# A change to a kernel

A Trainium2 kernel in raw Bass. Each change is traced through the code before it is run; then its result is given, and at the end why.

## The inputs

From the reference program:

~~~python
D_MODEL = 1024
BATCH = 1
SEQ = 256
DEPTH = 2
N_EVEN = (DEPTH + 1) // 2
N_ODD = DEPTH // 2
HEAD_DIM = 64
ATT_HEADS = 8
ATT_WIDTH = ATT_HEADS * HEAD_DIM
DILATED_BRANCHES = ((128, 1), (512, 4), (2048, 16))
ATT_QBLOCK = 64
ROPE_THETA = 10000.0
SGU_GROUPS = 8
SGU_DIM = 64
SGU_WIDTH = SGU_GROUPS * SGU_DIM
SGU_CHUNK = 128
IN_WIDTH = 3 * ATT_WIDTH + 2 * SGU_WIDTH
MIX_WIDTH = ATT_WIDTH + SGU_WIDTH
S5_GROUP = 16
S5_GROUPS = D_MODEL // S5_GROUP
S5_STATE = 64
PEER_HEADS = 8
PEER_QDIM = 256
PEER_HALF = PEER_QDIM // 2
PEER_NKEYS = 128
PEER_EXPERTS = PEER_NKEYS * PEER_NKEYS
PEER_TOPK = 16
PEER_TBLOCK = 128
RMS_EPS = 1e-6
LN_EPS = 1e-5
kernel_name = 'hybrid_dilated_sgu_s5_peer'
_drawn_inputs = setup_inputs
def setup_inputs(seed: int = 0) -> dict:
    key = jax.random.key(seed)
    ks = iter(jax.random.split(key, 32))
    def nrm(shape, scale):
        return scale * jax.random.normal(next(ks), shape, jnp.float32)
    n = jnp.arange(S5_STATE, dtype=jnp.float32)
    return {
        'x': nrm((BATCH, SEQ, D_MODEL), 1.0),
        'norm_mix_g': 1.0 + nrm((DEPTH, D_MODEL), 0.02),
        'norm_ffn_g': 1.0 + nrm((DEPTH, D_MODEL), 0.02),
        'final_norm_g': 1.0 + nrm((D_MODEL,), 0.02),
        'mix_w_in': nrm((N_EVEN, D_MODEL, IN_WIDTH), D_MODEL ** -0.5),
        'sgu_norm_g': 1.0 + nrm((N_EVEN, SGU_GROUPS, SGU_DIM), 0.02),
        'sgu_w': nrm((N_EVEN, SGU_GROUPS, SGU_CHUNK, SGU_CHUNK), SGU_CHUNK ** -0.5),
        'sgu_b': 1.0 + nrm((N_EVEN, SGU_GROUPS, SGU_CHUNK), 0.02),
        'mix_w_out': nrm((N_EVEN, MIX_WIDTH, D_MODEL), MIX_WIDTH ** -0.5),
        's5_lambda_re': -0.5 + nrm((N_ODD, S5_GROUPS, S5_STATE), 0.01),
        's5_lambda_im': math.pi * n + nrm((N_ODD, S5_GROUPS, S5_STATE), 0.01),
        's5_b_re': nrm((N_ODD, S5_GROUPS, S5_STATE, S5_GROUP), (2 * S5_GROUP) ** -0.5),
        's5_b_im': nrm((N_ODD, S5_GROUPS, S5_STATE, S5_GROUP), (2 * S5_GROUP) ** -0.5),
        's5_c_re': nrm((N_ODD, S5_GROUPS, S5_GROUP, S5_STATE), S5_STATE ** -0.5),
        's5_c_im': nrm((N_ODD, S5_GROUPS, S5_GROUP, S5_STATE), S5_STATE ** -0.5),
        's5_d': nrm((N_ODD, D_MODEL), 1.0),
        's5_log_step': jax.random.uniform(next(ks), (N_ODD, S5_GROUPS), jnp.float32,
                                          minval=math.log(1e-3), maxval=math.log(1e-1)),
        'glu_w': nrm((N_ODD, D_MODEL, D_MODEL), D_MODEL ** -0.5),
        'glu_b': nrm((N_ODD, D_MODEL), 0.01),
        'peer_wq': nrm((DEPTH, D_MODEL, PEER_HEADS * PEER_QDIM), D_MODEL ** -0.5),
        'peer_subkeys': nrm((DEPTH, 2, PEER_NKEYS, PEER_HALF), PEER_HALF ** -0.5),
        'peer_u': nrm((DEPTH, PEER_EXPERTS, D_MODEL), D_MODEL ** -0.5),
        'peer_v': nrm((DEPTH, PEER_EXPERTS, D_MODEL), PEER_HEADS ** -0.5),
    }
def setup_inputs(seed=0):
    import zlib
    import numpy as np
    out = dict(_drawn_inputs(seed))
    spreads = {}
    factors = {'final_norm_g': 27.582,
     'sgu_norm_g': 8.797,
     's5_lambda_re': 200.0,
     'glu_b': 32.29,
     'sgu_b': 2.926,
     's5_lambda_im': 31.84,
     's5_b_re': 38.728,
     's5_b_im': 38.32,
     's5_c_re': 41.056,
     's5_c_im': 39.984,
     's5_log_step': 36.016,
     'norm_ffn_g': 2.69}
    for name, (base, spread) in spreads.items():
        noise = np.random.default_rng([zlib.crc32(name.encode()), seed]).standard_normal(out[name].shape)
        drawn = base * np.exp(spread * noise) if base else spread * noise
        out[name] = __import__('jax').numpy.asarray(drawn.astype(out[name].dtype))
    for name, factor in factors.items():
        out[name] = (out[name] * factor).astype(out[name].dtype)
    return out
~~~

## The kernel

This version passes the check below. Parts that the changes do not touch are left out, as marked.

~~~python
import math
from contextlib import ExitStack
import concourse.bass as bass
from concourse import mybir
ALU = mybir.AluOpType
ACT = mybir.ActivationFunctionType
AX = mybir.AxisListType
F32 = mybir.dt.float32
U32 = mybir.dt.uint32
P = 128
SEQ = 256
D = 1024
T = SEQ // P
KC = D // P
HEADS, HD = 8, 64
AW = HEADS * HD
BANK = 512
# ... lines 18 to 26 stand in the diff
RMS_EPS, LN_EPS = 1e-6, 1e-5
SCALE = HD ** -0.5
LOWEST = -3.0e38
ROUND = 12582912.0
TWO_PI_HI = 6.28125
TWO_PI_LO = 2 * math.pi - 6.28125
# ... lines 33 to 41 stand in the diff
GLU_USE = [12, 18]
Q_USE = {(0, 0): 2, (0, 1): 3, (0, 2): 4, (0, 3): 7, (1, 3): 8, (1, 0): 9, (1, 1): 10, (1, 2): 11,
# ... lines 44 to 62 stand in the diff
        work[n + slot // TOPK].setdefault(slot % TOPK, []).extend(stages)
    def query(n, slot, phase, b):
        at(n, slot, ("q_mm", phase, b, 0, 3))
        at(n, slot + 1, ("q_mm", phase, b, 3, 6))
        at(n, slot + 2, ("q_mm", phase, b, 6, 8))
        at(n, slot + 3, ("q_in", phase, b))
        at(n, slot + 4, ("q_turn", phase, b))
        at(n, slot + 6, ("q_copy", phase, b))
# ... lines 71 to 82 stand in the diff
        at(n, slot + 2, (name, *which, 6, 8))
# ... lines 84 to 92 stand in the diff
    at(1, 3, ("sgu_norm", 1))
    at(1, 4, ("sgu_mm", 1))
    at(1, 5, ("sgu_gate", 1))
    attention(1, 6, 1)
# ... lines 97 to 104 stand in the diff
    at(3, 7, ("w_sum", 1, 1))
    norm(3, 8, 3)
    query(3, 14, 0, 3)
# ... lines 108 to 114 left out
    for t in range(T):
# ... lines 116 to 121 left out
        for c in range(KC):
            slot = 11 + 10 * c
# ... lines 124 to 143 left out
        for b in range(4):
            query(g, 103 + 6 * b, 2 + t, b)
    at(24, 2, ("y_sum", 6))
    norm(24, 3, 8)
    return work
WORK = between()
LAST = [("y_sum", 7), ("norm_sq", 9), ("norm_ms", 9), ("norm_sd", 9), ("norm_h", 9)]
C_ID, C_CNT, C_NEG, C_COS, C_SIN, C_NSIN, C_IOTA, C_TIME, C_HPI, C_ONE = 0, 128, 512, 896, 960, 1024, 1088, 1104, 1232, 1233
C_ALL = 1361
def trunk(nc, x_in, vecs, cols_in, cst_in, w_in, sgu_g, sgu_wT, sgu_bT, w_out, s5_par, s5_b, s5_c, glu_w, wq, skT, uv_tab,
          out):
    with ExitStack() as ctx:
        def sb(name, shape, dt=F32):
            return ctx.enter_context(nc.sbuf_tensor(name, shape, dt))
        def sem(name):
            return ctx.enter_context(nc.semaphore(name))
        x = sb("x", [P, T, D])
        h = sb("h", [P, T, D])
# ... lines 162 to 169 stand in the diff
        ncs, gsum, grec = ([tiny[:, 8 + 2 * i + e:9 + 2 * i + e] for e in range(2)] for i in range(3))
        sq_warm = tiny[:, 14:15]
        rings = sb("rings", [P, 8 * 2 * D])
        wst = sb("wst", [P, 2, KC, BANK])
        mem = sb("mem", [P, 9472])
        dgs = sb("dgs", [P, KC * BANK])
        scr = sb("scr", [P, 2048])
        sgw = sb("sgw", [P, D])
        ps = ctx.enter_context(nc.psum_tensor("ps", [P, 8, BANK], F32))
        def four(bank):
            return ps[:, bank, :].rearrange("p (a s) -> p a s", a=4)
# ... lines 181 to 183 left out
        cos_t = cst[:, C_COS:C_COS + 64].rearrange("p (t k) -> p t k", t=T)
        sin_t = cst[:, C_SIN:C_SIN + 64].rearrange("p (t k) -> p t k", t=T)
        nsin_t = cst[:, C_NSIN:C_NSIN + 64].rearrange("p (t k) -> p t k", t=T)
        iota16 = cst[:, C_IOTA:C_IOTA + 16]
# ... lines 188 to 195 stand in the diff
        def part(start, size, pattern="p (a s) -> p a s", **dims):
            ap = mem[:, start:start + size]
            return ap.rearrange(pattern, **dims) if dims else ap
        akT, aqT = part(0, 1024, a=4), part(1024, 1024, a=4)
        vv, zu, zg = (part(2048 + 1024 * i, 1024, a=T) for i in range(3))
        E = [part(5120 + BANK * i, BANK) for i in range(2)]
        PT = [part(6144 + BANK * i, BANK) for i in range(2)]
        sg_tmp, sg_gain = (part(7168 + BANK * i, BANK) for i in range(2))
        rot_a, rot_b = (part(8448 + BANK * i, BANK) for i in range(2))
# ... lines 205 to 215 stand in the diff
        top = sb("top", [P, 2, TOPK])
        top_i = sb("top_i", [P, 2, TOPK], U32)
        top_f = sb("top_f", [P, 2, TOPK])
        pos_i = sb("pos_i", [P, TOPK], U32)
# ... lines 220 to 241 left out
        ld_x = [sem(f"ld_x{t}") for t in range(T)]
        ld_id, ld_win0b, ld_cst, ld_sgu, ld_sk, ld_s5, ld_c, ld_b, st_out = (
            sem(n) for n in ("ld_id", "ld_win0b", "ld_cst", "ld_sgu", "ld_sk", "ld_s5", "ld_c", "ld_b", "st_out"))
        ld_win = [sem(f"ld_win{n}") for n in range(5)]
# ... lines 246 to 252 stand in the diff
         p_done, pT_done, pT_act, sp_done, o_done, mix_done, mT_done, mT_act, mT_dve) = (sem(n) for n in (
             "z_done", "z_dve", "z_act", "sgm_ok", "qkT_done", "qT_act", "kT_dve", "lnv_done", "lsd_done", "g_done",
             "sc_done", "nm_done", "ex_done", "p_done", "pT_done", "pT_act", "sp_done", "o_done", "mix_done",
             "mT_done", "mT_act", "mT_dve"))
        (qs_act, qt_done, qt_dve, s_done, s_act, idx_ok, cs_ok, exp_ok, share_ok, dot_ok, v_done, diag_ok) = (
            sem(n) for n in ("qs_act", "qt_done", "qt_dve", "s_done", "s_act", "idx_ok", "cs_ok", "exp_ok",
                             "share_ok", "dot_ok", "v_done", "diag_ok"))
        (dt_ok, th_ok, dec_ok, thr_ok, cs5_ok, n_ok, csn_ok, b_ok, bT_done, bT_act, whole_ok, frac_ok, tab_ok, xs_done,
         w_ok, d_ok, cz_zero, cz_ok, yc_done, g_ok, gT_done, sig_ok) = (
             sem(n) for n in (
# ... lines 263 to 268 left out
        def bc(ap, dims):
            at = dims.index(None)
            for _ in range(at):
                ap = ap.unsqueeze(1)
# ... lines 273 to 278 stand in the diff
            c = 2 * (b if p == 0 else (b + 1) % 4)
            return slice(c, c + 2)
        def z_evacs(zi, on_dve):
            return sum((n < 2) == on_dve for _, n in Z_ORDER[:zi])
        @block.sync
        def _(sp):
            def load_vec(v):
                if v:
                    sp.wait_ge(h_done, 2 * v)
                r = VEC_ROW[v]
                sp.dma_start(vec[:, :], vecs[r:r + 1, :].to_broadcast([P, D])).then_inc(ld_vec, 16)
            def load_row(t):
                sp.wait_ge(tab_ok, KC * (t + 1))
                sp.dma_start(glu_row, vecs[6:7, :]).then_inc(ld_row, 16)
# ... lines 293 to 305 left out
            def load_win(n, k0=0, k1=KC):
                sem_ = ld_win0b if k0 else ld_win[n]
                sp.dma_start(win[n][:, k0:k1, :], w_v[:, k0:k1, n * BANK:(n + 1) * BANK]).then_inc(sem_, 16)
            sp.dma_start(x[:, 0, :], x_in[0:P, :]).then_inc(ld_x[0], 16)
            sp.dma_start(ident, cst_in[:, C_ID:C_ID + P]).then_inc(ld_id, 16)
            sp.dma_start(cols[:, :], cols_in).then_inc(ld_col, 16)
# ... lines 312 to 314 left out
            sp.dma_start(cst[:, P:], cst_in[:, P:]).then_inc(ld_cst, 16)
            sp.dma_start(x[:, 1, :], x_in[P:2 * P, :]).then_inc(ld_x[1], 16)
# ... lines 317 to 319 left out
            sp.dma_start(sgw[:, :], sgu_wT).then_inc(ld_sgu, 16)
            sp.dma_start(sg_gain, sgu_g.to_broadcast([P, AW])).then_inc(ld_sgu, 16)
            sp.dma_start(sgb[:, :], sgu_bT).then_inc(ld_sgu, 16)
            sp.dma_start(s5p[:, :], s5_par).then_inc(ld_s5, 16)
            load_w(0, 1)
            load_vec(0)
            sp.dma_start(sk[:, :, :, :], skT).then_inc(ld_sk, 16)
            load_w(2, 3, 4, 5, 6)
            sp.wait_ge(sp_done, T)
# ... lines 329 to 334 stand in the diff
            load_w(11, 12)
            load_row(0)
            load_w(13, 14, 15, 16, 17, 18)
# ... lines 338 to 341 left out
            for t in range(T):
                sp.wait_ge(h_done, 5 + t)
                sp.dma_start(out[t * P:(t + 1) * P, :], h[:, t, :]).then_inc(st_out, 16)
            sp.wait_ge(st_out, 16 * T)
        @block.gpsimd
        def _(pool):
# ... lines 348 to 351 left out
            for g in range(GROUPS * TOPK):
# ... lines 353 to 355 left out
                if g < RING and g % 2 == 0:
                    pool.wait_ge(z_done, 6 + g // 2)
                if g >= RING:
                    pool.wait_ge(v_done, g - RING + 1)
                nc.gpsimd.indirect_dma_start(
                    out=ring[g % RING], out_offset=None, in_=uv_tab,
                    in_offset=bass.IndirectOffsetOnAxis(ap=idx[n % 4][:, s:s + 1], axis=0)).then_inc(got[g % RING], 16)
        @block.scalar
        def _(act):
            A = nc.scalar
            def warm():
# ... lines 367 to 373 stand in the diff
                A.activation(h[:, t, :], x[:, t, :], ACT.Square, accum_out=ss[:, t:t + 1]).then_inc(sq_done, 1)
            def norm_sd(m):
                t = NORM_T[m]
# ... lines 377 to 404 stand in the diff
            def s5_dec():
                act.wait_ge(th_ok, 1)
                A.activation(dec, lrdt, ACT.Exp).then_inc(dec_ok, 1)
            def qkT_copy(t):
                act.wait_ge(qkT_done, 2 * t + 1)
                A.activation(aqT[:, :, t * P:(t + 1) * P], four(2), ACT.Copy).then_inc(qT_act, 1)
            def att_exp(a):
                t, units = att_units(a)
                keys = P * (t + 1)
                for i, (h0, nh) in enumerate(units):
                    act.wait_ge(nm_done, 2 * a + i + 1)
                    for j in range(nh):
                        c = 8 * t + h0 + 2 * j
                        e = E[i][:, j * keys:(j + 1) * keys]
                        ins = A.activation(e, e, ACT.Exp, bias=negmax[:, c:c + 1])
                    ins.then_inc(ex_done, 1)
            def att_pT_copy(a):
                for i in range(2):
                    act.wait_ge(pT_done, 2 * a + i + 1)
                    A.activation(PT[i], ps[:, 2 + i, :], ACT.Copy).then_inc(pT_act, 1)
# ... lines 425 to 431 stand in the diff
                k = Q_ORDER.index((p, b))
                act.wait_ge(w_used, Q_USE[p, b] + 1)
# ... lines 434 to 440 stand in the diff
                cols = score_cols(p, b)
                if p > 0:
                    last = cols.stop if p == 1 else PH * (p - 1) + 2 * b + 2
                    act.wait_ge(idx_ok, last)
                A.activation(S[:, cols, :], ps[:, 3, :].rearrange("p (a s) -> p a s", a=2),
                             ACT.Copy).then_inc(s_act, 1)
            def s5_trig():
# ... lines 448 to 451 left out
                A.activation(cs_, ab, ACT.Sin, bias=half_pi, scale=-1.0).then_inc(cs5_ok, 1)
# ... lines 453 to 456 left out
                A.activation(cos_n, cos_n, ACT.Sin, bias=half_pi, scale=-TURN).then_inc(csn_ok, 1)
            def s5_bT_copy():
                for b in range(4):
                    act.wait_ge(bT_done, b + 1)
                    A.activation(bT[:, 4 * b:4 * b + 4, :], four(b), ACT.Copy).then_inc(bT_act, 1)
# ... lines 462 to 468 left out
            def s5_tables(t, c):
# ... lines 470 to 476 left out
                A.activation(tab[ci % 2][:, 0, :, :], tab[ci % 2][:, 0, :, :], ACT.Sin, bias=half_pi,
                             scale=-TURN).then_inc(tab_ok, 1)
# ... lines 479 to 487 left out
            def s5_cmat(t, c):
# ... lines 489 to 494 left out
                for g in range(2):
                    half = slice(64 * g, 64 * g + 64)
                    for v, (r, sign) in enumerate(((0, 1.0), (0, -1.0), (1, -1.0))):
                        A.activation(cmat[ci % 2][half, :, v, 16 * g:16 * g + 16], c_raw[half, r, 4 * c:4 * c + 4, :],
                                     ACT.Copy, scale=sign).then_inc(cz_ok, 1)
                A.activation(one_diag[:, :], ident, ACT.Copy, scale=d_skip[:, c:c + 1]).then_inc(dd_ok, 1)
            def s5_gelu(t, half):
                act.wait_ge(yc_done, KC * t + 4 * (half + 1))
                A.activation(hTs[t][:, 4 * half:4 * half + 4, :], four(4 + 2 * t + half),
                             ACT.Gelu_apprx_tanh).then_inc(g_ok, 1)
            def glu_sig(t, b):
                act.wait_ge(w_used, GLU_USE[t] + b + 1)
                A.activation(gate[:, b * BANK:(b + 1) * BANK], ps[:, 2 + b, :], ACT.Tanh, scale=0.5).then_inc(sig_ok, 1)
            def gate_exp(n):
# ... lines 509 to 511 left out
                A.activation(gexp[n % 2][:, :], cs[n % 2][:, :], ACT.Exp, bias=ncs[n % 2],
                             accum_out=gsum[n % 2]).then_inc(exp_ok, 1)
            def weights(g):
# ... lines 515 to 522 stand in the diff
                A.activation(gel[i][:, every], dots[i][:, every], ACT.Gelu_apprx_tanh)
                act.drain()
                for c in cols:
                    A.activation(wgt[i][:, c], gel[i][:, c], ACT.Copy, scale=share[i][:, c])
                act.drain()
# ... lines 528 to 534 stand in the diff
                for name, *args in stages:
                    if name in stage:
                        stage[name](*args)
# ... lines 538 to 548 left out
        def _(pe):
            PE = nc.tensor
            moved = {}
            def banks_2_3():
                for what in moved:
                    pe.wait_ge(*moved[what])
            def wait_hT(m):
                pe.wait_ge(hT_act, m + 1)
                pe.wait_ge(hT_dve, m + 1)
            def turn(bank, src, done):
                for a in range(4):
                    ins = PE.transpose(ps[:, bank, a * P:(a + 1) * P], src[:, a * P:(a + 1) * P], ident)
                ins.then_inc(done, 1)
            def product(bank, lhs, rhs, done, k0=0, k1=KC, halves=False):
                for k in range(k0, k1):
                    if halves and k == KC // 2:
                        pe.wait_ge(ld_win0b, 16)
                    ins = PE.matmul(ps[:, bank, :], lhs[:, k, :], rhs[:, k, :], start=(k == 0), stop=(k == KC - 1))
                if k1 == KC:
                    ins.then_inc(done, 1)
            def stream(bank, t, use, k0=0, k1=KC):
                w = block_of(use)
# ... lines 571 to 607 stand in the diff
                    pe.wait_ge(pT_act, 2)
                    banks_2_3()
                for w in range(2):
                    turn(2 + w, qk[w], qkT_done)
                moved["q"], moved["k"] = (qT_act, t + 1), (kT_dve, t + 1)
            def att_scores(a):
# ... lines 614 to 617 left out
                for i, (h0, nh) in enumerate(units):
                    for j in range(nh):
                        hd = h0 + 2 * j
                        r = slice(HD * (hd % 2), HD * (hd % 2) + HD)
                        ins = PE.matmul(ps[:, i, j * keys:(j + 1) * keys], aqT[r, hd // 2, t * P:(t + 1) * P],
                                        akT[r, hd // 2, 0:keys], start=True, stop=True)
                    ins.then_inc(sc_done, 1)
            def att_pT(a):
                banks_2_3()
                for i in range(2):
                    pe.wait_ge(p_done, 2 * a + i + 1)
                    turn(2 + i, E[i], pT_done)
# ... lines 630 to 635 stand in the diff
                        hd = h0 + 2 * j
                        for kt in range(t + 1):
                            blk = j * (t + 1) + kt
                            ins = PE.matmul(ps[:, 6, hd * HD:(hd + 1) * HD], PT[i][:, blk * P:(blk + 1) * P],
                                            vv[:, kt, hd * HD:(hd + 1) * HD], start=(kt == 0), stop=(kt == t))
                ins.then_inc(o_done, 1)
# ... lines 642 to 663 stand in the diff
                    wait_hT(Q_NORM[p])
                    banks_2_3()
                stream(2, p % T, Q_USE[p, b], k0, k1)
            def q_turn(p, b):
                k = Q_ORDER.index((p, b))
                banks_2_3()
                pe.wait_ge(qs_act, k + 1)
                turn(3, qs, qt_done)
                moved["qs"] = (qs_act, k + 1)
            def q_score(p, b):
# ... lines 674 to 676 left out
                for a in range(4):
                    ins = PE.matmul(ps[:, 3, a * P:(a + 1) * P], qT[:, a, :], sk[:, p // T, a % 2, :], start=True, stop=True)
                ins.then_inc(s_done, 1)
                moved["scores"] = (s_act, k + 1)
            def s5_bT():
                pe.wait_ge(b_ok, 1)
                banks_2_3()
                for b in range(4):
                    for a in range(4):
                        c, r = (4 * b + a) // 2, a % 2
                        ins = PE.transpose(ps[:, b, a * P:(a + 1) * P],
# ... lines 688 to 690 left out
            def s5_in(t, c):
# ... lines 692 to 698 left out
                for r in range(2):
                    for j in range(4):
                        rows = slice(32 * j, 32 * j + 32)
                        at = 2 * P * (c % 2) + P * r
                        ins = PE.matmul(ps[:, j, at:at + P], bT[rows, 2 * c + r, :], hTs[t][rows, c, :],
                                        start=True, stop=True)
                ins.then_inc(xs_done, 1)
            def s5_out(t, c):
# ... lines 707 to 710 left out
                bank, cols_ = 4 + 2 * t + c // 4, slice(P * (c % 4), P * (c % 4) + P)
# ... lines 712 to 714 left out
                for q, (z_, r, v) in enumerate(terms):
                    for j in range(4):
                        ins = PE.matmul(ps[32 * j:32 * j + 32, bank, cols_], m[:, j, v, :], z_[:, r, j, :],
                                        start=False, stop=(q == 3))
                ins.then_inc(yc_done, 1)
            def gate_T(t, b):
                pe.wait_ge(g_ok, 2 * t + b + 1)
                for a in range(4):
                    ins = PE.transpose(ps[:, b, a * P:(a + 1) * P], hTs[t][:, 4 * b + a, :], ident)
                ins.then_inc(gT_done, 1)
            def glu_mm(t, b, k0, k1):
                pe.wait_ge(g_ok, 2 * t + 1 + (k1 > 4))
# ... lines 727 to 733 left out
                for k in range(k0, k1):
                    ins = PE.matmul(ps[:, 2 + b, :], hTs[t][:, k, :], wst[:, w % 2, k, :], start=False, stop=(k == KC - 1))
                if k1 == KC:
# ... lines 737 to 744 stand in the diff
                    ins = PE.matmul(ps[64 * b:64 * b + 64, 4 + 2 * t + half, :], diag[rows, g % DIAGS, rows],
                                    ring[g % RING][rows, D + b * BANK:D + (b + 1) * BANK],
                                    start=(g % (PH * TOPK) == 0), stop=(g % (PH * TOPK) == PH * TOPK - 1))
                ins.then_inc(v_done, 1)
            stage = dict(norm_T=norm_T, z=z, qk_turn=qk_turn, att_scores=att_scores, att_pT=att_pT, att_o=att_o, sgu_mm=sgu_mm,
                         mix_T=mix_T, w_mm=w_mm, q_mm=q_mm, q_turn=q_turn, q_score=q_score, s5_bT=s5_bT, s5_in=s5_in,
# ... lines 751 to 764 left out
        def _(dve):
            V = nc.vector
            def norm_ms(m):
                t = NORM_T[m]
                dve.wait_ge(sq_done, m + 1)
                V.tensor_scalar(ms[:, t:t + 1], ss[:, t:t + 1], 1.0 / D, RMS_EPS, ALU.mult, ALU.add).then_inc(ms_done, 1)
            def norm_r(m):
                t = NORM_T[m]
# ... lines 773 to 800 stand in the diff
            def z_out(zi):
                t, w = Z_ORDER[zi]
# ... lines 803 to 809 stand in the diff
                V.tensor_tensor(b4[:, :, 0, :], z4[:, :, 1, :], bc(nsin_t[:, t, :], [HEADS, None]), ALU.mult)
                V.tensor_tensor(b4[:, :, 1, :], z4[:, :, 0, :], bc(sin_t[:, t, :], [HEADS, None]), ALU.mult)
# ... lines 812 to 814 left out
                V.tensor_tensor(qk[w], rot_a, rot_b, ALU.add).then_inc(z_dve, 1)
# ... lines 816 to 833 left out
            def qkT_copy(t):
                dve.wait_ge(qkT_done, 2 * t + 2)
                V.tensor_copy(akT[:, :, t * P:(t + 1) * P], four(3)).then_inc(kT_dve, 1)
            def att_max(a):
                t, units = att_units(a)
                for i, (h0, nh) in enumerate(units):
                    cols = slice(8 * t + h0, 8 * t + h0 + 2 * nh - 1, 2)
# ... lines 841 to 846 left out
            def att_den(a):
                t, units = att_units(a)
                for i, (h0, nh) in enumerate(units):
                    cols = slice(8 * t + h0, 8 * t + h0 + 2 * nh - 1, 2)
# ... lines 851 to 855 left out
            def sgu_var(t):
# ... lines 857 to 868 left out
            def sgu_norm(t):
# ... lines 870 to 877 left out
            def sgu_gate(t):
                dve.wait_ge(sp_done, t + 1)
                dve.wait_ge(z_act, 3 + 3 * t)
# ... lines 881 to 887 stand in the diff
                V.reciprocal(rden[:, 8 * t:8 * t + 8], den[:, 8 * t:8 * t + 8])
                dve.drain()
# ... lines 890 to 896 stand in the diff
                dve.wait_ge(w_used, WOUT_USE[t] + b + 1)
                residual(t, b, ps[:, 2 + b, :])
            def q_copy(p, b):
                k = Q_ORDER.index((p, b))
                dve.wait_ge(qt_done, k + 1)
                if k > 0:
                    dve.wait_ge(s_done, k)
                V.tensor_copy(qT, four(3)).then_inc(qt_dve, 1)
            def y_sum(r):
                phase = (2, 4, 6, 7).index(r)
                t = phase % T
                dve.wait_ge(v_done, TOPK * PH * (phase + 1))
                for b in range(2):
                    for half in range(2):
                        xs = x[64 * half:64 * half + 64, t, b * BANK:(b + 1) * BANK]
                        ins = V.tensor_tensor(xs, xs, ps[64 * b:64 * b + 64, 4 + 2 * t + half, :], ALU.add)
                    ins.then_inc(x_done, 1)
            def s5_n():
# ... lines 915 to 924 left out
            def s5_k():
# ... lines 926 to 948 left out
            def s5_scaled(r):
# ... lines 950 to 953 left out
                for g in range(2):
                    half = slice(64 * g, 64 * g + 64)
                    ins = V.tensor_tensor(bs[half, :, r, :, g, :],
# ... lines 957 to 971 left out
            def s5_rot(t, c):
                ci = KC * t + c
                if ci == KC:
                    dve.wait_ge(csn_ok, 1)
                    zr, zi = z_last[:, 0, :], z_last[:, 1, :]
# ... lines 977 to 1001 left out
            def s5_scan(t, c):
                dve.wait_ge(dt5_ok, KC * t + c + 1)
                for r in range(2):
                    w = by_cos[:, r, :, :].rearrange("p j s -> p (j s)")
                    ins = V.tensor_tensor_scan(w, decay.rearrange("p j s -> p (j s)"), w, 0.0, ALU.mult, ALU.add)
# ... lines 1007 to 1078 left out
            def dot_product(g):
                n, s, t = g // TOPK, g % TOPK, g // TOPK // PH % T
                u = ring[g % RING][:, 0:D]
                dve.wait_ge(got[g % RING], 16 * (g // RING + 1))
                V.tensor_tensor_reduce(out=u, in0=u, in1=h[:, t, :], scale=1.0, scalar=0.0, op0=ALU.mult, op1=ALU.add,
# ... lines 1084 to 1090 stand in the diff
                          route_gate=route_gate)
            def run(stages):
                for name, *args in stages:
# ... lines 1094 to 1131 left out
def kernel(x, norm_mix_g, norm_ffn_g, final_norm_g, mix_w_in, sgu_norm_g, sgu_w, sgu_b, mix_w_out, s5_lambda_re,
# ... lines 1133 to 1138 left out
    def states(v):
        v = a(v)
        v = v.reshape((32, 2, 64) + v.shape[2:])
        return v.transpose((1, 2, 0) + tuple(range(3, v.ndim))).reshape((P, 32) + v.shape[3:])
    log_step = np.broadcast_to(a(s5_log_step)[0][:, None], (64, 64))
    data = {
# ... lines 1145 to 1151 stand in the diff
        "sgu_wT": a(sgu_w)[0].transpose(2, 0, 1).reshape(P, 8 * P),
        "sgu_bT": a(sgu_b)[0].T,
        "w_out": a(mix_w_out)[0],
# ... lines 1155 to 1172 left out
~~~

## The check

Each version is built for the chip and then run in the instruction-level simulator with its race detector on. The run must end, and the outputs must be finite and agree with the reference within bounds. A version can fail by a data race, a semaphore race, a deadlock, NaN or inf, wrong values, a read of memory that it has not written, or a refusal by the build. The simulator fills memory that was never written with NaN and refuses most reads of bytes that still belong to an earlier tile.

## Change 1, to the kernel above

~~~diff
--- before.py
+++ after.py
@@ -18,9 +18,9 @@
 PH, NK, TOPK = 8, 128, 16
 EXPERTS = NK * NK
 GROUPS = 2 * T * PH
-RING = 9
+RING = 10
 PACE = 1
-DIAGS = 16
+DIAGS = 8
 ROUTE = {0: "route_keys", 2: "route_pairs", 4: "route_best", 6: "route_index", 8: "route_gate"}
 EXP_AT = 6
 S5_TILES = 32
@@ -33,9 +33,9 @@
 INV_TWO_PI = 1 / (2 * math.pi)
 TURN = 6.2831845
 PI_BELOW = 3.1415925
-NORM_T = [0, 1, 0, 1, 0, 0, 1, 1, 0, 1]
-MIX_NORMS = [0, 1, 4, 6]
-FFN_NORMS = [2, 3, 5, 7, 8, 9]
+NORM_T = [0, 0, 1, 1, 0, 0, 1, 1, 0, 1]
+MIX_NORMS = [0, 2, 4, 6]
+FFN_NORMS = [1, 3, 5, 7, 8, 9]
 FFN_VEC = [0, 0, 1, 1, 2, 2]
 VEC_ROW = [1, 3, 4]
 WOUT_USE = [0, 5]
@@ -44,19 +44,20 @@
          (2, 0): 14, (2, 1): 15, (2, 2): 16, (2, 3): 17, (3, 0): 20, (3, 1): 21, (3, 2): 22, (3, 3): 23}
 SHARED_USE = 8
 Q_ORDER = list(Q_USE)
-Q_NORM = [2, 3, 5, 7]
+Q_NORM = [1, 3, 5, 7]
 Z_ORDER = [(0, 0), (0, 1), (0, 2), (0, 4), (0, 3), (1, 0), (1, 1), (1, 2), (1, 4), (1, 3)]
-PRELUDE = [("norm_T", 0), ("hT_copy", 0), ("norm_sq", 0), ("norm_ms", 0), ("norm_sd", 0), ("norm_r", 0),
+PRELUDE = [("norm_T", 0, 0), ("norm_T", 0, 1), ("hT_copy", 0), ("norm_sq", 0), ("norm_ms", 0), ("norm_sd", 0), ("norm_r", 0),
            ("z", 0, 0, 8), ("z_out", 0), ("z", 1, 0, 8), ("z_out", 1), ("z", 2, 0, 8), ("z_out", 2),
            ("qk_turn", 0), ("qkT_copy", 0), ("att_scores", 0), ("att_max", 0), ("att_exp", 0), ("att_den", 0),
-           ("norm_sq", 1), ("norm_ms", 1), ("norm_sd", 1), ("norm_r", 1), ("z", 3, 0, 8), ("z_out", 3),
-           ("sgu_var", 0), ("sgu_sd", 0), ("sgu_norm", 0), ("z", 4, 0, 8), ("z_out", 4),
-           ("att_pT", 0), ("att_pT_copy", 0), ("att_o", 0), ("norm_T", 1), ("hT_copy", 1), ("sgu_mm", 0), ("sgu_gate", 0),
-           ("z", 5, 0, 3), ("mix", 0), ("mix_T", 0), ("mixT_copy", 0), ("z", 5, 3, 4),
-           ("warm",), ("w_mm", 0, 0, 0, 8), ("w_sum", 0, 0), ("w_mm", 0, 1, 0, 8), ("w_sum", 0, 1), ("z", 5, 4, 8),
-           ("norm_sq", 2), ("norm_ms", 2), ("norm_sd", 2), ("norm_h", 2), ("norm_T", 2), ("hT_copy", 2), ("z_out", 5),
-           ("z", 6, 0, 1), ("q_mm", 0, 0, 0, 8), ("q_in", 0, 0), ("z", 6, 1, 2), ("q_turn", 0, 0), ("q_copy", 0, 0),
-           ("z", 6, 2, 3), ("q_score", 0, 0), ("q_keep", 0, 0), ("z", 6, 3, 8)]
+           ("z", 3, 0, 8), ("z_out", 3), ("sgu_var", 0), ("att_pT", 0), ("att_pT_copy", 0), ("z", 4, 0, 4),
+           ("sgu_sd", 0), ("sgu_norm", 0), ("att_o", 0), ("mix", 0), ("sgu_mm", 0), ("mix_T", 0, 0), ("mixT_act", 0),
+           ("z", 4, 4, 8), ("z_out", 4), ("sgu_gate", 0), ("warm",), ("w_mm", 0, 0, 0, 4), ("mix_T", 0, 1), ("mixT_dve", 0),
+           ("w_mm", 0, 1, 0, 4), ("w_mm", 0, 0, 4, 8), ("w_sum", 0, 0), ("w_mm", 0, 1, 4, 6), ("norm_T", 1, 0),
+           ("w_mm", 0, 1, 6, 8), ("w_sum", 0, 1), ("norm_T", 1, 1), ("hT_copy", 1),
+           ("norm_sq", 1), ("norm_ms", 1), ("norm_sd", 1), ("norm_r", 1), ("norm_T", 2, 0), ("norm_T", 2, 1),
+           ("q_mm", 0, 0, 0, 8), ("hT_copy", 2), ("q_in", 0, 0), ("norm_h", 1), ("z", 5, 0, 1), ("q_turn", 0, 0),
+           ("q_copy", 0, 0), ("z", 5, 1, 2), ("q_score", 0, 0), ("q_keep", 0, 0),
+           ("norm_sq", 2), ("norm_ms", 2), ("norm_sd", 2), ("z", 5, 2, 8), ("z", 6, 0, 8)]
 def between():
     work = {n: {} for n in range(GROUPS)}
     def at(n, slot, *stages):
@@ -71,12 +72,16 @@
         at(n, slot + 7, ("q_score", phase, b))
         at(n, slot + 9, ("q_keep", phase, b))
     def norm(n, slot, m):
-        for i, name in enumerate(("norm_sq", "norm_ms", "norm_sd", "norm_h", "norm_T", "hT_copy")):
-            if m < 8 or i < 4:
-                at(n, slot + i, (name, m))
+        if m < 8:
+            at(n, slot, ("norm_T", m, 0), ("norm_T", m, 1))
+            at(n, slot + 2, ("hT_copy", m))
+        for i, name in enumerate(("norm_sq", "norm_ms", "norm_sd")):
+            at(n, slot + i, (name, m))
+        at(n, slot + 3, ("norm_r", m), ("norm_h", m))
     def mix_norm(n, slot, m):
-        for i, name in enumerate(("norm_sq", "norm_ms", "norm_sd", "norm_r", "norm_d", "norm_T", "hT_copy")):
-            at(n, slot + i, (name, m))
+        for i, names in enumerate((("norm_sq",), ("norm_ms",), ("norm_sd",), ("norm_r",), ("norm_d",), ("norm_T",), ("hT_copy",))):
+            for name in names:
+                at(n, slot + i, *([(name, m, 0), (name, m, 1)] if name == "norm_T" else [(name, m)]))
     def product(n, slot, name, *which):
         at(n, slot, (name, *which, 0, 3))
         at(n, slot + 1, (name, *which, 3, 6))
@@ -84,9 +89,12 @@
     def attention(n, slot, a):
         for i, name in enumerate(("att_scores", "att_max", "att_exp", "att_den", "att_pT", "att_pT_copy", "att_o")):
             at(n, slot + i, (name, a))
-    at(0, 0, ("z_out", 6), ("z", 7, 0, 8), ("z", 8, 0, 8), ("z", 9, 0, 8), ("z_out", 7), ("z_out", 8), ("z_out", 9))
-    at(0, 2, ("qk_turn", 1))
-    at(0, 3, ("qkT_copy", 1))
+    at(0, 0, ("norm_r", 2), ("z_out", 5), ("z", 7, 0, 8))
+    at(0, 1, ("z_out", 6), ("z", 8, 0, 8))
+    at(0, 2, ("z", 9, 0, 4), ("z_out", 7))
+    at(0, 3, ("z", 9, 4, 8), ("qk_turn", 1))
+    at(0, 4, ("z_out", 8))
+    at(0, 5, ("z_out", 9), ("qkT_copy", 1))
     query(0, 6, 0, 1)
     at(1, 1, ("sgu_var", 1))
     at(1, 2, ("sgu_sd", 1))
@@ -97,8 +105,8 @@
     query(1, 13, 0, 2)
     attention(2, 6, 2)
     at(2, 14, ("mix", 1))
-    at(2, 15, ("mix_T", 1))
-    at(3, 0, ("mixT_copy", 1))
+    at(2, 15, ("mix_T", 1, 0), ("mix_T", 1, 1))
+    at(3, 0, ("mixT_act", 1), ("mixT_dve", 1))
     product(3, 1, "w_mm", 1, 0)
     at(3, 4, ("w_sum", 1, 0))
     product(3, 4, "w_mm", 1, 1)
@@ -162,8 +170,9 @@
         hTs = [sb(f"hT{t}", [P, KC, P]) for t in range(T)]
         cst = sb("cst", [P, C_ALL])
         vec = sb("vec", [P, D])
+        dia = sb("dia", [P, DIAGS * P])
         one_diag = sb("one_diag", [P, P])
-        cols = sb("cols", [P, 3 * KC])
+        cols = sb("cols", [P, 5 * KC])
         sk = sb("sk", [P, 2, 2, NK])
         tiny = sb("tiny", [P, 16])
         ss, ms, sd, rstd = (tiny[:, T * i:T * (i + 1)] for i in range(4))
@@ -188,8 +197,8 @@
         time_row = cst[:, C_TIME:C_TIME + P]
         half_pi = cst[:, C_HPI:C_HPI + 1]
         one_row = cst[0:1, C_ONE:C_ONE + P]
-        mix_gain = [cols[:, KC * i:KC * (i + 1)] for i in (0, 0, 1, 1)]
-        d_skip = cols[:, 2 * KC:3 * KC]
+        norm_gain = [cols[:, KC * i:KC * (i + 1)] for i in (0, 1, 0, 1, 2, 3, 2, 3)]
+        d_skip = cols[:, 4 * KC:5 * KC]
         win = [rings[:, 4096 * i:4096 * (i + 1)] for i in range(3)] + [dgs[:, :], rings[:, 12288:16384]]
         win = [w.rearrange("p (k n) -> p k n", k=KC) for w in win]
         qk = [scr[:, 1024 + BANK * w:1536 + BANK * w] for w in range(2)]
@@ -205,11 +214,11 @@
         negmax, den, rden = (sb(n, [P, 16]) for n in ("negmax", "den", "rden"))
         mu, var, lsd, lrs = (sb(n, [P, 8]) for n in ("mu", "var", "lsd", "lrs"))
         sgb = sb("sgb", [P, 8])
-        ring = [rings[:, 2 * D * i:2 * D * (i + 1)] for i in range(8)] + [dgs[:, 2 * D:4 * D]]
+        ring = [rings[:, 2 * D * i:2 * D * (i + 1)] for i in range(8)] + [dgs[:, 2 * D * i:2 * D * (i + 1)] for i in range(2)]
         qs = part(8448, BANK)
         qT = part(8960, BANK, a=4)
         S = scr[:, :].rearrange("p (g k) -> p g k", g=PH)
-        diag = dgs[:, 0:DIAGS * P].rearrange("p (s t) -> p s t", s=DIAGS)
+        diag = dia[:, :].rearrange("p (s t) -> p s t", s=DIAGS)
         cand = sb("cand", [P, 512])
         cand_a, cand_b = cand[:, 0:256], cand[:, 256:512]
         key_b = cand_b.rearrange("p (a k) -> p a k", a=2)
@@ -246,7 +255,7 @@
         ld_w = [sem(f"ld_w{i}") for i in range(2)]
         ld_vec, ld_col, ld_row = sem("ld_vec"), sem("ld_col"), sem("ld_row")
         got = [sem(f"got{b}") for b in range(RING)]
-        r_ok, rd_ok, sn_done, dt5_ok, dd_ok = (sem(n) for n in ("r_ok", "rd_ok", "sn_done", "dt5_ok", "dd_ok"))
+        sg_done, r_ok, rd_ok, sn_done, dt5_ok, dd_ok = (sem(n) for n in ("sg_done", "r_ok", "rd_ok", "sn_done", "dt5_ok", "dd_ok"))
         sq_done, ms_done, sd_done, h_done, nT_done, hT_act, hT_dve, x_done, w_used = (sem(n) for n in (
             "sq_done", "ms_done", "sd_done", "h_done", "nT_done", "hT_act", "hT_dve", "x_done", "w_used"))
         (z_done, z_dve, z_act, sgm_ok, qkT_done, qT_act, kT_dve, lnv_done, lsd_done, g_done, sc_done, nm_done, ex_done,
@@ -273,6 +282,10 @@
             for _ in range(len(dims) - 1 - at):
                 ap = ap.unsqueeze(len(ap.shape))
             return ap.to_broadcast([ap.shape[0]] + [ap.shape[1 + at] if d is None else d for d in dims])
+        def norm_bank(m, b):
+            return b + (4 if m == 2 else 0)
+        def z_bank(zi):
+            return 4 + zi % 2 + (2 if zi >= 5 else 0)
         def block_of(use):
             return use - (use >= SHARED_USE)
         def score_cols(p, b):
@@ -329,6 +342,7 @@
             sp.dma_start(c_raw, s5_c).then_inc(ld_c, 16)
             load_w(7)
             sp.wait_ge(mix_done, T)
+            sp.wait_ge(sg_done, T)
             sp.dma_start(b_raw, s5_b).then_inc(ld_b, 16)
             load_w(8, 9, 10)
             load_vec(1)
@@ -367,7 +381,7 @@
                 A.activation(sq_warm, half_pi, ACT.Sqrt)
             def norm_sq(m):
                 t = NORM_T[m]
-                if m < 2:
+                if m in (0, 2):
                     act.wait_ge(ld_x[t], 16)
                 else:
                     act.wait_ge(x_done, 2 * (m - 1))
@@ -377,28 +391,25 @@
                 act.wait_ge(ms_done, m + 1)
                 A.activation(sd[:, t:t + 1], ms[:, t:t + 1], ACT.Sqrt).then_inc(sd_done, 1)
             def norm_d(m):
-                act.wait_ge(r_ok, MIX_NORMS.index(m) + 1)
+                act.wait_ge(r_ok, m + 1)
                 if m == 6:
                     act.wait_ge(yc_done, KC)
                 A.activation(one_diag[:, :], ident, ACT.Copy, scale=rstd[:, NORM_T[m]:NORM_T[m] + 1]).then_inc(rd_ok, 1)
             def hT_copy(m):
                 act.wait_ge(nT_done, 2 * m + 1)
                 hT = hTs[NORM_T[m]]
-                if m in MIX_NORMS:
-                    act.wait_ge(ld_col, 16)
-                    g = mix_gain[MIX_NORMS.index(m)]
-                    for k in range(4):
-                        ins = A.activation(hT[:, k, :], ps[:, 0, k * P:(k + 1) * P], ACT.Copy, scale=g[:, k:k + 1])
-                    ins.then_inc(hT_act, 1)
-                else:
-                    A.activation(hT[:, 0:4, :], four(0), ACT.Copy).then_inc(hT_act, 1)
+                act.wait_ge(ld_col, 16)
+                for k in range(4):
+                    ins = A.activation(hT[:, k, :], ps[:, norm_bank(m, 0), k * P:(k + 1) * P], ACT.Copy,
+                                       scale=norm_gain[m][:, k:k + 1])
+                ins.then_inc(hT_act, 1)
             def z_out(zi):
                 t, n = Z_ORDER[zi]
                 if n >= 2:
                     act.wait_ge(z_done, zi + 1)
                     dst, fn = {2: (vv, ACT.Copy), 3: (zu, ACT.Gelu_apprx_tanh), 4: (zg, ACT.Gelu_apprx_tanh)}[n]
-                    act.wait_ge(r_ok, t + 1)
-                    A.activation(dst[:, t, :], ps[:, 4 + zi % 2, :], fn, scale=rstd[:, t:t + 1]).then_inc(z_act, 1)
+                    act.wait_ge(r_ok, 2 * t + 1)
+                    A.activation(dst[:, t, :], ps[:, z_bank(zi), :], fn, scale=rstd[:, t:t + 1]).then_inc(z_act, 1)
             def s5_dt():
                 act.wait_ge(ld_s5, 16)
                 A.activation(dt_, log_step, ACT.Exp).then_inc(dt_ok, 1)
@@ -425,7 +436,7 @@
             def sgu_sd(t):
                 act.wait_ge(lnv_done, t + 1)
                 A.activation(lsd[:, :], var[:, :], ACT.Sqrt).then_inc(lsd_done, 1)
-            def mixT_copy(t):
+            def mixT_act(t):
                 act.wait_ge(mT_done, 2 * t + 1)
                 A.activation(hTs[t][:, 0:4, :], four(0), ACT.Copy).then_inc(mT_act, 1)
             def q_in(p, b):
@@ -434,7 +445,8 @@
                 act.wait_ge(z_dve, 3 if k == 0 else 4)
                 if k > 0:
                     act.wait_ge(qt_done, k)
-                A.activation(qs, ps[:, 2, :], ACT.Copy).then_inc(qs_act, 1)
+                act.wait_ge(r_ok, Q_NORM[p] + 1)
+                A.activation(qs, ps[:, 2, :], ACT.Copy, scale=rstd[:, p % T:p % T + 1]).then_inc(qs_act, 1)
             def q_keep(p, b):
                 k = Q_ORDER.index((p, b))
                 act.wait_ge(s_done, k + 1)
@@ -515,8 +527,8 @@
                 n, i = g // TOPK, g // TOPK % 2
                 cols = [slice(s, s + 1) for s in range(g % TOPK, g % TOPK + PACE)]
                 every = slice(g % TOPK, g % TOPK + PACE)
-                if g == 0:
-                    act.wait_ge(z_done, len(Z_ORDER))
+                if g >= DIAGS:
+                    act.wait_ge(v_done, g - DIAGS + 1)
                 if g % TOPK == 0:
                     act.wait_ge(share_ok, n + 1)
                 act.wait_ge(dot_ok, g + PACE)
@@ -528,7 +540,7 @@
                 for k, c in enumerate(cols):
                     A.activation(diag[:, (g + k) % DIAGS, :], ident, ACT.Copy, scale=wgt[i][:, c]).then_inc(diag_ok, 1)
             stage = dict(warm=warm, norm_sq=norm_sq, norm_sd=norm_sd, hT_copy=hT_copy, z_out=z_out, s5_dt=s5_dt, s5_dec=s5_dec,
-                         s5_bT_copy=s5_bT_copy, qkT_copy=qkT_copy, att_exp=att_exp, att_pT_copy=att_pT_copy, sgu_sd=sgu_sd, mixT_copy=mixT_copy,
+                         s5_bT_copy=s5_bT_copy, qkT_copy=qkT_copy, att_exp=att_exp, att_pT_copy=att_pT_copy, sgu_sd=sgu_sd, mixT_act=mixT_act,
                          q_in=q_in, q_keep=q_keep, s5_trig=s5_trig, s5_turns=s5_turns, s5_tables=s5_tables,
                          s5_decay=s5_decay, s5_cmat=s5_cmat, s5_gelu=s5_gelu, glu_sig=glu_sig, norm_d=norm_d)
             def run(stages):
@@ -571,37 +583,34 @@
                 if k0 == 0:
                     pe.wait_ge(ld_w[w % 2], 16 * (w // 2 + 1))
                 product(bank, hTs[t], wst[:, w % 2, :, :], w_used, k0, k1)
-            def norm_T(m):
-                t = NORM_T[m]
+            def norm_T(m, b):
+                t, bank = NORM_T[m], norm_bank(m, b)
                 if m == 0:
                     pe.wait_ge(ld_id, 16)
-                if m == 1:
-                    pe.wait_ge(p_done, 2)
-                if m < 2:
+                if m in (0, 2):
                     pe.wait_ge(ld_x[t], 16)
                 elif m in MIX_NORMS:
                     pe.wait_ge(rd_ok, MIX_NORMS.index(m) - 1)
                 else:
-                    pe.wait_ge(h_done, FFN_NORMS.index(m) + 1)
-                for b in range(2):
-                    if m < 2:
-                        turn(b, x[:, t, b * BANK:(b + 1) * BANK], nT_done)
-                    elif m in MIX_NORMS:
-                        for a in range(4):
-                            ins = PE.matmul(ps[:, b, a * P:(a + 1) * P], x[:, t, b * BANK + a * P:b * BANK + (a + 1) * P],
-                                            one_diag[:, :], start=True, stop=True)
-                        ins.then_inc(nT_done, 1)
-                    else:
-                        turn(b, h[:, t, b * BANK:(b + 1) * BANK], nT_done)
+                    pe.wait_ge(x_done, (2 * (m - 1) if m > 1 else 0) + b + 1)
+                if m == 1:
+                    pe.wait_ge(*((mT_act, 1), (mT_dve, 1))[b])
+                if m in (4, 6):
+                    for a in range(4):
+                        ins = PE.matmul(ps[:, bank, a * P:(a + 1) * P], x[:, t, b * BANK + a * P:b * BANK + (a + 1) * P],
+                                        one_diag[:, :], start=True, stop=True)
+                    ins.then_inc(nT_done, 1)
+                else:
+                    turn(bank, x[:, t, b * BANK:(b + 1) * BANK], nT_done)
             def z(zi, k0, k1):
                 t, n = Z_ORDER[zi]
                 if k0 == 0:
-                    wait_hT(t)
+                    wait_hT(2 * t)
                     pe.wait_ge(ld_win[n], 16)
-                if k0 == 0 and zi >= 2:
+                if k0 == 0 and zi >= 2 and zi not in (5, 6):
                     on_dve = Z_ORDER[zi - 2][1] < 2
                     pe.wait_ge(z_dve if on_dve else z_act, z_evacs(zi - 1, on_dve))
-                product(4 + zi % 2, hTs[t], win[n], z_done, k0, k1, halves=(n == 0))
+                product(z_bank(zi), hTs[t], win[n], z_done, k0, k1, halves=(n == 0))
             def qk_turn(t):
                 pe.wait_ge(z_dve, 2 * (t + 1))
                 if t == 1:
@@ -630,6 +639,8 @@
                 moved["pT"] = (pT_act, 2 * a + 2)
             def att_o(a):
                 t, units = att_units(a)
+                if a == 1:
+                    pe.wait_ge(z_act, z_evacs(len(Z_ORDER), False))
                 for i, (h0, nh) in enumerate(units):
                     pe.wait_ge(pT_act, 2 * a + i + 1)
                     for j in range(nh):
@@ -642,22 +653,22 @@
             def sgu_mm(t):
                 pe.wait_ge(sgm_ok, 1)
                 pe.wait_ge(g_done, t + 1)
+                if t == 1:
+                    pe.wait_ge(z_act, z_evacs(len(Z_ORDER), False))
                 for g in range(8):
                     cols = slice(g * 64, (g + 1) * 64)
                     ins = PE.matmul(ps[:, 7, cols], sgw[:, g * P:(g + 1) * P], zg[:, t, cols],
                                     start=True, stop=True)
                 ins.then_inc(sp_done, 1)
-            def mix_T(t):
-                pe.wait_ge(mix_done, t + 1)
-                if t == 0:
-                    wait_hT(1)
-                for b in range(2):
-                    turn(b, h[:, t, b * BANK:(b + 1) * BANK], mT_done)
+            def mix_T(t, b):
+                pe.wait_ge(*((mix_done, t + 1), (sg_done, t + 1))[b])
+                turn(b, h[:, t, b * BANK:(b + 1) * BANK], mT_done)
             def w_mm(t, b, k0, k1):
                 if k0 == 0:
                     pe.wait_ge(mT_act, t + 1)
+                    banks_2_3()
+                if k1 > 4:
                     pe.wait_ge(mT_dve, t + 1)
-                    banks_2_3()
                 stream(2 + b, t, WOUT_USE[t] + b, k0, k1)
             def q_mm(p, b, k0, k1):
                 if k0 == 0:
@@ -737,8 +748,6 @@
                     ins.then_inc(w_used, 1)
             def expert(g):
                 n, t = g // TOPK, g // TOPK // PH % T
-                if g == 0:
-                    pe.wait_ge(z_act, z_evacs(len(Z_ORDER), False))
                 pe.wait_ge(diag_ok, g + 1)
                 for half, b in ((0, 0), (1, 1), (0, 1), (1, 0)):
                     rows = slice(64 * half, 64 * half + 64)
@@ -773,28 +782,21 @@
                 dve.wait_ge(sd_done, m + 1)
                 V.reciprocal(rstd[:, t:t + 1], sd[:, t:t + 1]).then_inc(r_ok, 1)
                 dve.drain()
-                if m < 2:
+                if m in (0, 2):
                     dve.wait_ge(ld_cst, 16)
                     for w in (cos_t, sin_t, nsin_t):
                         V.tensor_scalar(w[:, t, :], w[:, t, :], rstd[:, t:t + 1], None, ALU.mult)
                     dve.drain()
             def norm_h(m):
                 t = NORM_T[m]
-                dve.wait_ge(sd_done, m + 1)
-                V.reciprocal(rstd[:, t:t + 1], sd[:, t:t + 1])
-                dve.drain()
                 dve.wait_ge(ld_vec, 16 * (FFN_VEC[FFN_NORMS.index(m)] + 1))
                 V.scalar_tensor_tensor(h[:, t, :], x[:, t, :], rstd[:, t:t + 1], vec[:, :], ALU.mult,
                                        ALU.mult).then_inc(h_done, 1)
             def hT_copy(m):
                 dve.wait_ge(nT_done, 2 * m + 2)
                 hT = hTs[NORM_T[m]][:, 4:8, :]
-                if m in MIX_NORMS:
-                    dve.wait_ge(ld_col, 16)
-                    V.tensor_tensor(hT, four(1), bc(mix_gain[MIX_NORMS.index(m)][:, 4:8], [None, P]),
-                                    ALU.mult).then_inc(hT_dve, 1)
-                else:
-                    V.tensor_copy(hT, four(1)).then_inc(hT_dve, 1)
+                dve.wait_ge(ld_col, 16)
+                V.tensor_tensor(hT, four(norm_bank(m, 1)), bc(norm_gain[m][:, 4:8], [None, P]), ALU.mult).then_inc(hT_dve, 1)
             def residual(t, b, term):
                 xs = x[:, t, b * BANK:(b + 1) * BANK]
                 V.tensor_tensor(xs, xs, term, ALU.add).then_inc(x_done, 1)
@@ -803,7 +805,7 @@
                 if w >= 2:
                     return
                 dve.wait_ge(z_done, zi + 1)
-                z4 = ps[:, 4 + zi % 2, :].rearrange("p (h a d) -> p h a d", h=HEADS, a=2)
+                z4 = ps[:, z_bank(zi), :].rearrange("p (h a d) -> p h a d", h=HEADS, a=2)
                 a4 = rot_a.rearrange("p (h a d) -> p h a d", h=HEADS, a=2)
                 b4 = rot_b.rearrange("p (h a d) -> p h a d", h=HEADS, a=2)
                 V.tensor_tensor(a4, z4, bc(cos_t[:, t, :], [HEADS, 2, None]), ALU.mult)
@@ -881,7 +883,7 @@
                 s3 = sg_tmp.rearrange("p (g d) -> p g d", g=8)
                 V.tensor_tensor(s3, ps[:, 7, :].rearrange("p (g d) -> p g d", g=8), bc(sgb[:, :], [None, 64]), ALU.add)
                 dve.drain()
-                V.tensor_tensor(h[:, t, AW:2 * AW], sg_tmp, zu[:, t, :], ALU.mult)
+                V.tensor_tensor(h[:, t, AW:2 * AW], sg_tmp, zu[:, t, :], ALU.mult).then_inc(sg_done, 1)
                 dve.drain()
             def mix(t):
                 dve.wait_ge(o_done, (1, 3)[t])
@@ -890,7 +892,7 @@
                 V.tensor_tensor(h[:, t, 0:AW].rearrange("p (h d) -> p h d", h=HEADS),
                                 ps[:, 6, :].rearrange("p (h d) -> p h d", h=HEADS),
                                 bc(rden[:, 8 * t:8 * t + 8], [None, HD]), ALU.mult).then_inc(mix_done, 1)
-            def mixT_copy(t):
+            def mixT_dve(t):
                 dve.wait_ge(mT_done, 2 * t + 2)
                 V.tensor_copy(hTs[t][:, 4:8, :], four(1)).then_inc(mT_dve, 1)
             def w_sum(t, b):
@@ -1084,7 +1086,7 @@
                                        accum_out=dots[n % 2][:, s:s + 1]).then_inc(dot_ok, 1)
             stage = dict(norm_ms=norm_ms, norm_h=norm_h, hT_copy=hT_copy, z_out=z_out, s5_th=s5_th, qkT_copy=qkT_copy,
                          att_max=att_max, att_den=att_den, sgu_var=sgu_var, sgu_norm=sgu_norm, sgu_gate=sgu_gate, mix=mix,
-                         mixT_copy=mixT_copy, w_sum=w_sum, q_copy=q_copy, y_sum=y_sum, s5_n=s5_n, s5_k=s5_k,
+                         mixT_dve=mixT_dve, w_sum=w_sum, q_copy=q_copy, y_sum=y_sum, s5_n=s5_n, s5_k=s5_k,
                          s5_b0=s5_b0, s5_b1=s5_b1, s5_rot=s5_rot,
                          s5_frac=s5_frac, s5_add=s5_add, s5_scan=s5_scan, s5_back=s5_back, glu_sum=glu_sum, norm_r=norm_r)
             router = dict(route_keys=route_keys, route_pairs=route_pairs, route_best=route_best, route_index=route_index,
@@ -1145,7 +1147,8 @@
         "x": a(x).reshape(SEQ, D),
         "vecs": np.stack([a(norm_mix_g)[0], a(norm_ffn_g)[0], a(norm_mix_g)[1], a(norm_ffn_g)[1], a(final_norm_g),
                           a(s5_d)[0], a(glu_b)[0]]),
-        "cols": np.concatenate([a(v)[i].reshape(KC, P).T for v, i in ((norm_mix_g, 0), (norm_mix_g, 1), (s5_d, 0))], axis=1),
+        "cols": np.concatenate([a(v)[i].reshape(KC, P).T for v, i in ((norm_mix_g, 0), (norm_ffn_g, 0), (norm_mix_g, 1),
+                                                                       (norm_ffn_g, 1), (s5_d, 0))], axis=1),
         "cst": constants(),
         "w_in": a(mix_w_in)[0],
         "sgu_g": a(sgu_norm_g)[0].reshape(1, AW),
~~~

### Trace

1. The diff, in its order:
 - `RING` 9→10, `DIAGS` 16→8: ring slots 8 and 9 fill `dgs`; `diag` moves to the new `dia`.
 - `NORM_T`, `MIX_NORMS`, `FFN_NORMS`, `Q_NORM`: norm 1 becomes tile 0's feed-forward norm, norm 2 becomes tile 1's mix norm.
 - `PRELUDE`, `norm`, `mix_norm`, group 0 slots: `norm_T` and `mix_T` split by half; `mixT_copy` becomes `mixT_act` and `mixT_dve`.
 - `cols` grows to five vectors; `norm_gain` replaces `mix_gain`.
 - `sg_done` added; sync waits on it before loading `b_raw`.
 - `norm_bank`, `z_bank`: norm 2 uses banks 4 and 5; z 5 to 9 use banks 6 and 7.
 - ACT: waits in `norm_sq`, `norm_d`, `hT_copy`, `z_out`, `q_in`, `weights`.
 - PE: `norm_T`, `z`, `att_o`, `sgu_mm`, `mix_T`, `w_mm`; `expert` loses its first wait.
 - DVE: `norm_r`, `norm_h`, `hT_copy`, `z_out`, `sgu_gate`. Host: five `cols` vectors.

2. Ring slots 8 and 9 overlay `win[3]` = `dgs[:, :]`. Pool waits `z_done, 6 + g // 2` at even g: g=0 → 6, g=4 → 8, g=8 → 10. z 9 is (1,3), the last reader of `win[3]`, and makes `z_done` 10. `dgs` has 4096 columns, exactly two slots of 2048. g=9 follows g=8 on the same queue. PE finishes z 9 at group 0 slot 3, and experts 0 to 3 need only gathers 0 to 3, so gather 8's wait adds no cycle.

3. `diag` has 8 slots. `if g >= DIAGS: act.wait_ge(v_done, g - DIAGS + 1)`: g=8 waits for expert 0, g=20 for expert 12. Slot g%8 was last read by expert g−8, which makes `v_done` g−7. The reuse is ordered.

4. Space: `dia` adds 4096 bytes per partition and `cols` adds 64. The allocations in the left-out lines stop an exact total.

5. Banks of z. Banks for z 0 to 9 are 4,5,4,5,4,7,6,7,6,7. z 5 and 6 skip the evacuation wait. Is bank 7 still being read by `sgu_gate(0)`? `mix_T(0,1)` made PE wait `sg_done` 1, which follows that read with a drain between. Bank 6 was read by `mix(0)`, whose `mix_done` PE awaited in `mix_T(0,0)`. z 7 waits `z_dve` 3 (z 0, 1, 5), z 8 waits `z_dve` 4, z 9 waits `z_act` 4. These close.

6. Does norm 2 overwrite banks 4 and 5 early? z 4 (bank 4) is drained by `z_out(4)`, making `z_act` 3; `sgu_gate(0)` waits for that before `sg_done`, which PE has awaited. z 3 (bank 5) feeds `sgu_norm(0)`, whose `g_done` `sgu_mm(0)` awaited. Expert 0 writes banks 4 and 5 without its old wait, but z 5 already did `wait_hT(2)`, so both norm 2 copies are finished. `att_o(1)` and `sgu_mm(1)` wait `z_act` 6 before reusing banks 6 and 7.

7. `hTs[0]` reuse: `mixT_act` overwrites chunks 0 to 3 after `mT_done` 1. That transpose is issued after `z(4,0,4)`, and the Trainium skill's TensorE page states that matmuls start and complete in program order. `mixT_dve` waits `mT_done` 2, after `z(4,4,8)`. Ordered.

8. `norm_sq(1)` must see x tile 0 after both residual halves, `w_sum(0,0)` and `w_sum(0,1)`, so it needs `x_done` 2. Its branch reads `if m in (0, 2)`, else `act.wait_ge(x_done, 2 * (m - 1))`. For m=1 that value is 0, which passes at once. In the old numbering the same norm was m=2 and waited 2.

9. Does something earlier on ACT supply the order? The stage before it is `hT_copy(1)`, with `act.wait_ge(nT_done, 2 * m + 1)`, so `nT_done` 3. PE increments in the order norm_T (0,0), (0,1), (1,0), (1,1). The third comes from `norm_T(1,0)`, which waits `x_done` 0+0+1 = 1. That proves `w_sum(0,0)` only. `norm_T(1,0)` is issued before `("w_mm", 0, 1, 6, 8)`, so `w_sum(0,1)`, waiting for that product's `w_used`, comes later. `ld_col` concerns the gain load. `mixT_act`, `z_out(4)` and `warm` precede the residual and give no edge from it.

10. The two accesses are therefore:
 - DVE: `V.tensor_tensor(xs, xs, term, ALU.add)` writes `x[:, 0, 512:1024]`.
 - ACT: `A.activation(h[:, t, :], x[:, t, :], ACT.Square, ...)` reads `x[:, 0, 0:1024]`.
 No semaphore joins them in either direction: `w_sum(0,1)` depends on PE's products, not on `sq_done` 2. After `nT_done` 3, ACT has four short copies to do while PE still has two product matmuls before DVE can add. Overlap in time is plausible, and the order is missing on every schedule. The sum of squares in `ss` may also miss half of the residual. Writing scratch into h tile 0 is separate and ordered, since both `mix_T` halves precede `nT_done` 3 on PE.

11. The companion count in `norm_T`: `pe.wait_ge(x_done, (2 * (m - 1) if m > 1 else 0) + b + 1)`. For m=3 this is 5 and then 6. At group 3 slot 8 the increments so far are `w_sum` (0,0), (0,1), (1,0), (1,1), four in all. The fifth would come from the first `y_sum`, which waits `v_done` 128 (`TOPK * PH * 1`). PE, standing in group 3, has issued at most about 57 experts and must pass this wait to issue more. `norm_sq(3)` waits 4, which agrees with the count of four. The later `glu_sum` works on phase results and cannot help. PE stays blocked there, so a hang follows if the run gets that far.

12. Remaining places, briefly. `norm_gain` has eight entries for norms 0 to 7, matching the host order of `cols`. `q_in` waits `r_ok` `Q_NORM[p]+1`: 2 for norm 1, which `norm_r(1)` supplies. `z_out` waits `2 * t + 1`, 1 and 3, matching norms 0 and 2. `mix_T(1, b)` waits `sg_done` 2 and `mix_done` 2, both supplied.

13. Weighing: two faults appear. The unordered read of x by `norm_sq(1)` is in the prelude and is certain on every schedule. The impossible `x_done` 5 for `norm_T(3, 0)` is also certain, but lies in group 3, much later in the run. The race detector should meet the first one before PE stops, so the forecast is a data race on x tile 0, with the hang behind it.

Verdict before the run: it fails with a data race (chance of passing: 2 in 100).

### Result

The version failed with a data race.

~~~text
RaceCondition: Single-core race (core 0)
WRITE(x) without proper synchronization with prior op READ(x) which is Activation instruction #28, but this WRITE is only synchronized with Activation instructions through #22.
Prior Instruction I-2259 : ACT Activation wait:S[x_done]>=0 out=[dt.float32@h_set:[[2048, 128], [1, 1024]], dt.float32@tiny_set:[[16, 128], [1, 1]]] in=[dt.float32@x_set:[[2048, 128], [1, 1024]], 0, 1, 0] func=ActivationFunctionType.Square  update:S[sq_done]++1
Current Instruction I-10793 : DVE TensorTensor wait:S[w_used]>=2 out=[dt.float32@x_set+512:[[2048, 128], [1, 512]]] in=[dt.float32@x_set+512:[[2048, 128], [1, 512]], dt.float32@ps_set+1536:[[4096, 128], [1, 512]]] op=AluOpType.add  update:S[x_done]++1
~~~

## Trying a fix

Steps 8 to 10 found this: `x_done>=0` is `norm_sq(1)`; the DVE write is `w_sum(0,1)`. The read must wait for 2. Step 11's `norm_T(3,b)` needs 3 and 4. `LAST` also omits `norm_r` 9, although `norm_h` lost its reciprocal.

~~~diff
--- before.py
+++ after.py
@@ -156,5 +156,5 @@
     return work
 WORK = between()
-LAST = [("y_sum", 7), ("norm_sq", 9), ("norm_ms", 9), ("norm_sd", 9), ("norm_h", 9)]
+LAST = [("y_sum", 7), ("norm_sq", 9), ("norm_ms", 9), ("norm_sd", 9), ("norm_r", 9), ("norm_h", 9)]
 C_ID, C_CNT, C_NEG, C_COS, C_SIN, C_NSIN, C_IOTA, C_TIME, C_HPI, C_ONE = 0, 128, 512, 896, 960, 1024, 1088, 1104, 1232, 1233
 C_ALL = 1361
@@ -385,5 +385,5 @@
                     act.wait_ge(ld_x[t], 16)
                 else:
-                    act.wait_ge(x_done, 2 * (m - 1))
+                    act.wait_ge(x_done, 2 * max(m - 1, 1))
                 A.activation(h[:, t, :], x[:, t, :], ACT.Square, accum_out=ss[:, t:t + 1]).then_inc(sq_done, 1)
             def norm_sd(m):
@@ -593,5 +593,5 @@
                     pe.wait_ge(rd_ok, MIX_NORMS.index(m) - 1)
                 else:
-                    pe.wait_ge(x_done, (2 * (m - 1) if m > 1 else 0) + b + 1)
+                    pe.wait_ge(x_done, 2 * max(m - 2, 0) + b + 1)
                 if m == 1:
                     pe.wait_ge(*((mT_act, 1), (mT_dve, 1))[b])
~~~

`norm_sq(1)` now reads after both residual halves. For norms 3, 5 and 7, the two transposes wait for 3 and 4, 7 and 8, 11 and 12, ending where `norm_sq` waits. `norm_r` 9 supplies the final tile's fresh reciprocal and its drain. No storage is added. The main risk is another fault in left-out stage placements, especially `glu_sum` before norms 5 and 7, or in the moved banks; the printed counts otherwise close. Chance of passing: 84 in 100.

The patched version deadlocked.

~~~text
DeadlockException: Deadlock detected!
simulate(): machine quiescent with 21 timeline(s) still parked — deadlock:
  Core 0: DVE waits for PE, PE waits for ACT, ACT waits for DVE.
  Core 0: DVE is stuck at I-10808 (TensorCopy, kernel.py:906): qt_done (Sem169) is 0 and must be >= 1. PE I-6811 (Matmult, kernel.py:572) would add 1, but comes 3 instructions after I-6808, where PE is stuck; 15 more instructions would add to it.
  Core 0: PE is st
~~~

### A second try, on top of the first

The first race is gone; a stall that it hid now shows. DVE is stuck in `q_copy` at `qt_done` 0. PE needs `qs_act` 1 for the first `q_turn`, and ACT's `q_in(0,0)` asks `z_dve` 3; the message is cut before their values. Only z 0, 1 and 5 supply three. The new order puts `z_out` 5 in group 0, behind `q_copy(0,0)` on DVE, so the count stays 2. `qs` shares columns from 8448 with `rot_a`, so `q_in(0,0)` must wait for `z_out` 1, count 2. The other side closes: `norm_r(2)` precedes `z_out` 5 and waits `sd_done` 3, which ACT makes after `q_keep(0,0)` has awaited `s_done` 1. Later queries still need 4. Mending the count keeps the new order.

~~~diff
--- before.py
+++ after.py
@@ -443,5 +443,5 @@
                 k = Q_ORDER.index((p, b))
                 act.wait_ge(w_used, Q_USE[p, b] + 1)
-                act.wait_ge(z_dve, 3 if k == 0 else 4)
+                act.wait_ge(z_dve, 2 if k == 0 else 4)
                 if k > 0:
                     act.wait_ge(qt_done, k)
~~~

With 2, `q_in(0,0)` can run, followed by `q_turn`, `q_copy`, `q_score` and `q_keep`, before `z_out` 5 reuses both rotation buffers. The next query waits for 4, after z 6, so no buffer is shared unordered. Storage is unchanged. The remaining risk is a later fault that the deadlock hid, in the left-out stage order or in the moved banks; the printed waits of group 0 close. Chance of passing: 84 in 100.

The patched version passed the check.

The patched version passed; it was not run on a chip. The last hunk cures the prelude hang: `z_dve` 2 still covers the earlier `rot_a` reads, and the change's order and overlap stay. The passing run does not prove the `norm_T` count or `norm_r` 9 separately. The first forecast's "the printed counts otherwise close" is false: `q_in(0,0)` awaited 3, with 2 reachable. Both forecasts left stage placements in unprinted lines open.

## Why change 1 failed

Two accesses to the same columns of `x` on different engines, one of them a write, need a semaphore order. That rule comes from the message and the code. In the kernel before the change this norm was m=2, so the same expression waited 2 and protected the read.

The second rule is that a wait must be met by increments that do not depend on the waiting stage. Before the change, the prelude held `z_out` 5 ahead of the first query, so `z_dve` 3 was reachable.

A run on a chip could be harmed. The Trainium skill's architecture page says that engines run in parallel unless a semaphore joins them, so `ss` could miss the second half's residual.

The trace in hindsight. The forecast was right about the data race. Steps 8 to 10 decided it.

Step 13's "two faults appear" is false: the printed code holds four. The first try's run showed the third, the prelude hang at `q_in(0, 0)`. The fourth is that `LAST` lacked `norm_r(9)`, although `norm_h` no longer computes `rstd`, which would leave a stale scale.

Step 11's count is right: 5 is awaited with 4 made, though the prelude hang would come first. The patched version has 3 and 4 instead. Neither this fault nor the missing `norm_r` was run alone. Step 11 on `glu_sum` and step 6 on `sgu_norm` rested on left-out lines.

To carry over. When stages are renumbered or moved, evaluate every wait formula and every fixed count at its new place. A threshold of 0 orders nothing, and one that needs increments which can only follow the waiting stage hangs.
